# A change to a kernel

A Trainium2 kernel in raw Bass. Each change is traced through the code before it is run; then its result is given, and at the end why.

## The inputs

From the reference program:

~~~python
D_MODEL = 2048
BATCH = 1
SEQ = 256
DEPTH = 1
N_DIFF_HEADS = 8
DIFF_QK_DIM = 64
DIFF_V_DIM = 2 * DIFF_QK_DIM
N_DSA_HEADS = 8
DSA_HEAD_DIM = 128
N_IDX_HEADS = 16
IDX_DIM = 64
INDEX_TOPK = 256
D_FF = ((8 * D_MODEL // 3 + 255) // 256) * 256
ROPE_THETA = 500000.0
ROPE_FRACTION = 4
Q_BLOCK = 128
ADA_CHUNKS = 6
RMS_EPS = 1e-6
DIFF_Q = N_DIFF_HEADS * 2 * DIFF_QK_DIM
DIFF_K = N_DIFF_HEADS * 2 * DIFF_QK_DIM
DIFF_V = N_DIFF_HEADS * DIFF_V_DIM
DSA_Q = N_DSA_HEADS * DSA_HEAD_DIM
DSA_K = DSA_HEAD_DIM
DSA_V = DSA_HEAD_DIM
IDX_Q = N_IDX_HEADS * IDX_DIM
IDX_K = IDX_DIM
IDX_W = N_IDX_HEADS
PROJ_SIZES = (DIFF_Q, DIFF_K, DIFF_V, DSA_Q, DSA_K, DSA_V, IDX_Q, IDX_K, IDX_W)
PROJ_TOTAL = sum(PROJ_SIZES)
MIX_WIDTH = DIFF_V + N_DSA_HEADS * DSA_HEAD_DIM
GRID_W = 64
N_META = 16
EPS = 1e-6
NEG_INF = -1e30
NA_HEADS = 8
NA_HEAD_DIM = 128
NA_WIN_ROWS = 8
NA_WIN_COLS = 16
NA_COL_BLOCK = 16
NA_KEY_COLS = NA_COL_BLOCK + NA_WIN_COLS
MLA_HEADS = 8
MLA_Q_RANK = 512
def setup_inputs(seed=0):
    out = dict(first_inputs(seed))
    for name, value in second_inputs(seed + 1).items():
        if name != "x":
            out[name + "_2"] = value
    return out
def setup_inputs(seed=0):
    import zlib
    import numpy as np
    out = dict(_drawn_inputs(seed))
    spreads = {}
    factors = {'g_ffn_post': 3.429,
     'lambda_q1': 8.0,
     'na_q_g_2': 3.783,
     'na_k_g_2': 3.006,
     'na_meta_bias_2': 11.905,
     'mla_cq_g_2': 4.405,
     'mla_q_g_2': 4.319,
     'mla_k_g_2': 4.763,
     'conv_b_2': 30.433,
     'na_rpb_2': 5.655,
     'na_out_g_2': 2.758,
     'mla_out_g_2': 2.79,
     'ffn_norm_g_2': 4.083}
    for name, (base, spread) in spreads.items():
        noise = np.random.default_rng([zlib.crc32(name.encode()), seed]).standard_normal(out[name].shape)
        drawn = base * np.exp(spread * noise) if base else spread * noise
        out[name] = __import__('jax').numpy.asarray(drawn.astype(out[name].dtype))
    for name, factor in factors.items():
        out[name] = (out[name] * factor).astype(out[name].dtype)
    return out
~~~

## The kernel

This version passes the check below. Parts that the changes do not touch are left out, as marked.

~~~python
import math
from collections import deque
from contextlib import ExitStack
import numpy as np
import concourse.bass as bass
from concourse import mybir
P = 128
F32 = mybir.dt.float32
F32R = mybir.dt.float32r
I32 = mybir.dt.int32
ALU = mybir.AluOpType
ACT = mybir.ActivationFunctionType
# ... lines 13 to 110 left out
    def pe(self, fn, after=(), sig=None):
        return self.put("tensor", fn, after, sig, 1)
    def act(self, fn, after=(), sig=None):
        return self.put("scalar", fn, after, sig, 1)
    def dve(self, fn, after=(), sig=None):
        return self.put("vector", fn, after, sig, 1)
    def pool(self, fn, after=(), sig=None):
        return self.put("gpsimd", fn, after, sig, 1)
    def dma(self, out, src, after=(), sig=None):
# ... lines 120 to 139 left out
    def __init__(self, w, kts, cols, tiles, moving, n, evac, before=None, native=False, later=None, gap=2):
        self.w, self.kts, self.cols, self.tiles = w, kts, cols, tiles
        self.moving, self.n, self.evac, self.before = moving, n, evac, before
# ... lines 143 to 148 left out
def build(nc, io, out_dram):
    with ExitStack() as ctx:
# ... lines 151 to 162 left out
        def alias(name, off, shape, dt=F32):
# ... lines 164 to 207 left out
        free = [[] for _ in range(8)]
# ... lines 209 to 216 left out
        def mul(o, a, b, after=(), sig="dve_seq"):
            return dve(lambda e: e.tensor_tensor(o, a, b, ALU.mult), after, sig)
        def add(o, a, b, after=(), sig="dve_seq"):
            return dve(lambda e: e.tensor_tensor(o, a, b, ALU.add), after, sig)
        def sub(o, a, b, after=(), sig="dve_seq"):
            return dve(lambda e: e.tensor_tensor(o, a, b, ALU.subtract), after, sig)
        def vcopy(o, a, after=(), sig="dve_seq"):
            return dve(lambda e: e.tensor_copy(o, a), after, sig)
        def zero(o, after=(), sig="dve_seq"):
# ... lines 226 to 230 left out
        def stt(o, a, s, op0, b, op1, after=(), sig="dve_seq"):
            return dve(lambda e: e.scalar_tensor_tensor(out=o, in0=a, scalar=s, in1=b, op0=op0, op1=op1), after, sig)
        def add_max(o, a, b, mx, after=(), sig="dve_seq"):
            return dve(lambda e: e.tensor_tensor_reduce(out=o, in0=a, in1=b, scale=1.0, scalar=TAKEN, op0=ALU.add,
                                                        op1=ALU.max, accum_out=mx), after, sig)
        def recip(o, a, after=(), sig="dve_seq"):
            return dve(lambda e: e.reciprocal(o, a), after, sig)
        def acopy(o, a, after=(), sig="act_seq", scale=1.0):
            return act(lambda e: e.activation(o, a, ACT.Copy, scale=scale), after, sig)
        def afn(o, a, f, after=(), sig="act_seq", **kw):
            return act(lambda e: e.activation(o, a, f, **kw), after, sig)
        def mm(o, l, r, start=True, stop=True, after=(), sig=None, shared=False):
            return pe(lambda e: e.matmul(o, l, r, start=start, stop=stop, skip_group_check=shared), after, sig)
        def tr(o, a, k=P, after=(), sig=None):
            return pe(lambda e: e.transpose(o, a, con0[0:k, 0:k]), after, sig)
        bias_dram = nc.dram_tensor("na_bias", (8, 2, P, T), F32, kind="Internal").ap()
        plan = []
        at = {"dma": 0, "conv": 0, "ada": 0, "mm": 0, "slot": 0}
        ring, hi_ring = [], []
        los, adas = deque(), deque()
        user, taken = [None] * len(slot_off), [0] * len(slot_off)
        def take(slots, release):
            slot = min(slots, key=lambda s: taken[s])
            at["slot"] += 1
            taken[slot] = at["slot"]
            before, user[slot] = user[slot], release
            return slot, before
        def place(c, release):
            c["slot"], c["free"] = take(ring, release)
            c["release"] = release
            if c["kind"] == "mm" and not c["group"].native:
                c["hi"], c["hi_free"] = take(hi_ring, release)
            plan.append(c)
        def feed_dma(c):
            for src, o, w, k in c["src"]:
                c["land"] = dma(raw[c["slot"]][:, 0:k, o:o + w], src, [c["free"]], f"land{c['slot']}")
        def feed_conv(c):
            if c["kind"] == "ada":
                adas.extend((c, kk) for kk in range(c["k"]))
                return
            if c["group"].native:
                c["ready"] = c["land"]
                return
            k, w = c["k"], c["width"]
            r, h = raw[c["slot"]][:, 0:k, 0:w], whi[c["hi"]][:, 0:k, 0:w]
            t = acopy(h, r, [c["land"], c["hi_free"]], "w_hi")
            los.append((c, wlo[c["slot"]][:, 0:k, 0:w], r, h, t))
        def feed_adas(n):
            for _ in range(min(n, len(adas))):
                run_ada(*adas.popleft())
        def feed_los():
            while los:
                c, lo, r, h, t = los.popleft()
                c["ready"] = sub(lo, r, h.bitcast(F32), [t], "w_lo")
        def feed_dmas(end):
            while at["dma"] < min(len(plan), end):
                feed_dma(plan[at["dma"]])
                at["dma"] += 1
        def feed(n):
            feed_los()
            feed_adas(len(adas))
            feed_dmas(n + len(slot_off))
            while at["conv"] < len(plan) and at["conv"] <= n + 2 * AHEAD:
                if sum(c["kind"] == "mm" for c in plan[n + 1:at["conv"] + 1]) > AHEAD:
                    break
                feed_conv(plan[at["conv"]])
                at["conv"] += 1
        def plan_mm(group, i):
            kts = group.kts[i * CHUNK_K:(i + 1) * CHUNK_K]
            k = len(kts)
            at["mm"] += 1
            src, o = [], 0
            for lo, hi in group.cols:
                src.append((group.w[:, kts[0]:kts[0] + k, lo:hi], o, hi - lo, k))
                o += hi - lo
            place({"kind": "mm", "group": group, "kts": kts, "k": k, "src": src, "width": o, "first": i == 0,
                   "last": (i + 1) * CHUNK_K >= len(group.kts)}, ("mm_chunk", at["mm"]))
        def chunks_of(group):
            return (len(group.kts) + CHUNK_K - 1) // CHUNK_K
        def plan_group(group, between=None):
            for i in range(chunks_of(group)):
                plan_mm(group, i)
                if between:
                    between()
        def tiled(w):
            return w.rearrange("(k p) n -> p k n", p=P)
        w_ada = tiled(io["w_ada"])
        def plan_ada(g, i):
            at["ada"] += 1
            place({"kind": "ada", "g": g, "k0": i * CHUNK_K, "k": CHUNK_K,
# ... lines 321 to 327 stand in the diff
        m_banks, m_busy, m_given = [M_BANK, T_BANK], [False] * 8, [-9] * 8
        evac_due = [False] * 8
        def spawn(gen, lane=None):
            if lane is None:
                lane = turn[0] % 2
                turn[0] += 1
            lanes[lane].append(gen(lane))
        def lane_step(ln):
            if not lanes[ln]:
                return False
            try:
                return next(lanes[ln][0]) != "wait"
            except StopIteration:
                lanes[ln].popleft()
                return True
        def unit(keys, gen):
            waiting.append((keys, gen))
        def pipe_step(gap):
            step["now"] += 1
            moved = bool(active)
            for g in list(active):
                if next(g, "end") == "end":
                    active.remove(g)
            if waiting and step["now"] - step["last"] >= gap and all(k in tok for k in waiting[0][0]):
                g = waiting.popleft()[1](step["units"])
                step["units"] += 1
                step["last"] = step["now"]
                moved = True
                if next(g, "end") != "end":
                    active.append(g)
# ... lines 358 to 364 stand in the diff
                assert pump(), "side tasks wait for one another"
        def need(*keys):
            while any(k not in tok for k in keys):
                yield "wait"
        def wait_for(*keys):
            while any(k not in tok for k in keys):
                assert pump(), keys
        def take_m():
            yield
            while True:
                for b in m_banks:
                    if not m_busy[b] and not evac_due[b] and step["quarter"] - m_given[b] >= 2:
                        m_busy[b] = True
                        return b
                yield "wait"
        def pipe_banks():
            m_banks[:] = [M_BANK]
            while m_busy[S_BANK] or m_busy[T_BANK]:
                yield
        def give_m(b, *after):
            free[b] = list(after)
            m_busy[b] = False
            m_given[b] = step["quarter"]
        def side(quarter, gap):
            step["quarter"] += 1
            if quarter == 2:
                feed_los()
            feed_adas(ADAS[quarter - 1])
            if quarter % 2:
# ... lines 394 to 401 stand in the diff
                if g.before:
                    g.before()
                while any(evac_due[bank] for bank, _, _ in g.tiles):
                    assert pump(), "an evacuation waits"
            order = [(kk, i) for kk in range(c["k"]) for i in range(len(g.tiles))]
            if c["last"]:
                order.sort(key=lambda o: (o[1], o[0]))
            bank_done, freed = {}, {}
            quarter = 0
            for j, (kk, i) in enumerate(order):
                while 4 * j >= (quarter + 1) * len(order):
                    quarter += 1
                    side(quarter, g.gap)
                bank, off, at_col = g.tiles[i]
                first = c["first"] and kk == 0
                last = c["last"] and kk == c["k"] - 1
                o = ps[bank][:, at_col:at_col + g.n]
                start = first and at_col == 0
                sig = "mm_chunk" if j == len(order) - 1 else ("bank_done" if last else None)
                moving = g.moving(c["kts"][kk])
                hold = [c["ready"]] + (free[bank] if first else []) + moving[-1]
                if g.native:
                    t = mm(o, raw[c["slot"]][:, kk, off:off + P], moving[0], start, last, hold, sig, True)
                else:
                    h = whi[c["hi"]][:, kk, off:off + P]
                    mm(o, h, moving[0], start, False, hold, None, True)
                    mm(o, h, moving[1], False, False, (), None, True)
                    t = mm(o, wlo[c["slot"]][:, kk, off:off + P], moving[0], False, last, (), sig, True)
                if last:
                    bank_done[bank] = t
            if c["last"]:
                for i, (bank, off, at_col) in enumerate(g.tiles):
                    if g.later:
                        evac_due[bank] = True
                        unit(g.later, lambda u, i=i, bank=bank, g=g: g.evac(i, ps[bank], bank_done[bank], bank))
                    else:
                        freed.setdefault(bank, []).extend(g.evac(i, ps[bank][:, at_col:at_col + g.n], bank_done[bank]))
                free_banks(freed)
            side(4, g.gap)
        def free_banks(freed):
            for bank in freed:
                free[bank] = freed[bank]
        def evacuated(bank, *after):
            free[bank] = list(after)
            evac_due[bank] = False
        acc_free, acc_last = [None, None], [[None, None], [None, None]]
        def acc_of(g):
            return g // 4 if g < 8 else g % 2
        acc_due = [False, False]
        late_sums = []
        def run_ada(c, kk):
            g, k = c["g"], c["k0"] + kk
            while k == 0 and acc_due[acc_of(g)]:
                assert pump(), "a sum waits"
            a = acc[acc_of(g)][k % 2][:, :]
            w = raw[c["slot"]][:, kk, :]
            sig = "ada_chunk" if kk == c["k"] - 1 else "dve_seq"
            if k < 2:
                t = ts(a, w, csil[:, k:k + 1], ALU.mult, after=[c["land"], t_csil, acc_free[acc_of(g)]], sig=sig)
            else:
                t = stt(a, w, csil[:, k:k + 1], ALU.mult, a, ALU.add, [c["land"], acc_last[acc_of(g)][k % 2]], sig)
            acc_last[acc_of(g)][k % 2] = t
            if k == KD - 1:
                a, b = acc[acc_of(g)]
                t = add(a[:, :], a[:, :], b[:, :], acc_last[acc_of(g)], "ada_acc")
                acc_due[acc_of(g)] = True
                (late_sums if g >= 20 else lanes[2]).append(column_sums(g, t))
        def column_sums(g, t):
            mb = yield from take_m()
            for j in range(4):
                t1 = mm(ps[mb][:, j * P:(j + 1) * P], acc[acc_of(g)][0][:, j * P:(j + 1) * P], ones, True, True,
                        [t, t_con0] + free[mb], "ada_sum", shared=True)
            acc_free[acc_of(g)], acc_due[acc_of(g)] = t1, False
            yield
            tok["mod", g] = add(mod[:, 4 * g:4 * g + 4], ps[mb][:, :].rearrange("p (j c) -> p j c", j=4)[:, :, 0],
                                vn("b_ada", 4 * g, 4), [t1, t_vec], "mod")
            give_m(mb, tok["mod", g])
            if 4 <= g < 8:
                yield from ada_first(g - 4)
        def run(a, b):
            for n in range(a, b):
                if plan[n]["kind"] == "mm":
                    feed(n)
                    run_mm(plan[n])
# ... lines 486 to 492 stand in the diff
            if addend is None:
                tv = ts(v, total, 1.0 / n, ALU.mult, EPS, ALU.add, after, "rs_v")
            else:
                tv = stt(v, total, 1.0 / n, ALU.mult, addend, ALU.add, after, "rs_v")
            if m is not None:
                give_m(m, tv)
            if read:
                read(tv)
            tl = afn(r, v, ACT.Ln, [tv])
            te = afn(r, r, ACT.Exp, [tl], "rs_e", scale=-0.5)
            yield
            a = mul(t, r, r, [te])
            b = stt(t, t, -0.5, ALU.mult, v, ALU.mult, [a])
            return stt(dst, t, 1.5, ALU.add, r, ALU.mult, [b], sig)
        def t3(w):
            return [tmp[:, j, 0:w] for j in range(3)]
        def sum_squares(src_of, ready_of, count, width, step, dst, n, key, also=()):
            def gen(lane):
                while evac_due[O_BANK]:
                    yield "wait"
                ring = [tok.get(("sqr", i)) for i in range(4)]
                made = {}
                lag = min(step, 2)
                for j in range(count + lag):
                    if j < count:
                        yield from need(*ready_of(j))
                        made[j] = afn(SQR[:, j % 4, 0:width], src_of(j), ACT.Square,
                                      [tok[r] for r in ready_of(j)] + [ring[j % 4]], "sq")
                    k = j - lag
                    if k >= 0:
                        ring[k % 4] = mm(ps[O_BANK][:, 0:width], ones, SQR[:, k % 4, 0:width], k == 0, k == count - 1,
                                         [made[k]] + (free[O_BANK] if k == 0 else []), "sq_sum")
                        tok["sqr", k % 4] = ring[k % 4]
                    if j % step == step - 1 and k < count - 1:
                        yield
                yield from need(*also)
                def read(tv):
                    free[O_BANK] = [tv]
                tok[key] = yield from rsqrt_steps(dst, ps[O_BANK][:, 0:width], n, t3(width),
                                                  [ring[(count - 1) % 4]] + [tok[a] for a in also], read=read)
            return gen
        def ln_exp():
            act(lambda e: e.preload_act_table_set("natural_log_exp_and_others"))
        t_con1 = ("ld_con1", 16)
        t_vec = dma(vec[:, :], io["vecs"], [], "ld_vec")
        t_con0 = dma(con0[:, :], io["con0"], [], "ld_con0")
        R1 = Region(p_off)
        posi = alias("posi", p_off, [P, T], I32)
        OD = alias("OD", p_off, [P, 2, 8, P])
        IQ = R1.new("IQ", [P, 8, T])
        B2H = alias("B2H", R1.off, [P, 8, T], F32R)
        DQ = R1.new("DQ", [P, 8, T])
        B2L = alias("B2L", R1.off, [P, 8, T], F32R)
        DK = R1.new("DK", [P, 8, T])
        DV = R1.new("DV", [P, 2, 8, P])
        SQ = R1.new("SQ", [P, 8, T])
        SK = R1.new("SK", [P, T])
        SV = R1.new("SV", [P, 2, P])
        MI = R1.new("MI", [P, T])
        IKZ = R1.new("IKZ", [P, 2, T])
        SELB = R1.new("SELB", [P, 2, T])
        H = alias("H", R1.off, [P, KD, T])
        BH = R1.new("BH", [P, 8, T], F32R)
        BL = R1.new("BL", [P, 8, T], F32R)
        VRAW = R1.new("VRAW", [P, 4, T])
        sc_a = R1.new("sc_a", [P, T])
        sc_b = R1.new("sc_b", [P, T])
        assert R1.off <= slot_off[SLOTS]
        r = Region(side_off)
        ws = r.new("ws", [P, 2, T])
        we = r.new("we", [P, 2, T])
        kz = [r.new(f"kz{i}", [P, 2, T]) for i in range(2)]
        wa = [r.new(f"wa{i}", [P, T]) for i in range(2)]
        pT = [r.new(f"pT{i}", [P, 2, P]) for i in range(2)]
        wq = r.new("wq", [P, P])
        wt = [[r.new(f"wt{i}{j}", [P, T]) for j in range(2)] for i in range(2)]
        assert r.off <= side_off + SIDE
        t_pos = dma(posi[:, :], io["positions"].partition_broadcast(P), [], "ld_pos")
        t_csil = afn(csil[:, :], vn("c", 0, 16), ACT.Silu, [t_vec], "csil")
        t_kz = [pool(lambda e, i=i: e.memset(kz[i][:, :, :], 0.0), [], "kz_clear") for i in range(2)]
# ... lines 573 to 633 left out
        def evac_rope(tile_of, rot, cos, sin, key, base):
            def evac(i, acc_, done):
                j = base + i
                t = acopy(tile_of(j), acc_[:, 0:T], [done], "proj")
                spawn(rope(tile_of(j), c1(rot), cos, sin, (key, j), t))
# ... lines 639 to 651 left out
        def evac_v(base):
            def evac(i, acc_, done):
                wait_for(("dv", i) if base else "sv")
                t = acopy(VRAW[:, i, :], acc_[:, 0:T], [done, tok.get(("vraw", i))], "proj")
                spawn(to_tokens(VRAW[:, i, :], DV[:, :, base + i, :], ("dv", base + i), t, i))
                return [t]
            return evac
        def evac_misc(i, acc_, done):
            dst = [MI[:, :], SK[:, :], VRAW[:, 0, :]][i]
            t = acopy(dst, acc_[:, 0:T], [done], "proj")
            if i == 0:
                tok["mi"] = t
                spawn(index_keys, 0)
            elif i == 1:
                spawn(rope(dst, c1("rot128"), cos128, sin128, "sk", t), 1)
            else:
                spawn(to_tokens(dst, SV[:, :, :], "sv", t, 0), 1)
# ... lines 669 to 732 left out
                tok["selb", qt] = add(SELB[:, qt, qt * P:nk], SELB[:, qt, qt * P:nk], c1("tri"), [t], "selb")
                yield
        def st(u, i, n=1):
            return small[:, 64 + 16 * (u % 2) + i:64 + 16 * (u % 2) + i + n]
        def transposed(u, a, t, n):
            for k in range(n):
                t1 = tr(ps[T_BANK][:, k * P:(k + 1) * P], a[:, k * P:(k + 1) * P], after=[t] + free[T_BANK], sig="transposed")
            tok["wa", u % 2] = t1
            yield
            t1 = acopy(pT[u % 2][:, 0:n, :], ps[T_BANK][:, 0:n * P].rearrange("p (k d) -> p k d", d=P),
                       [t1, tok.get(("pT", u % 2))], "pT_copy")
            free[T_BANK] = [t1]
            yield
            return t1
        def diff_unit(h, qt):
            def gen(u):
                yield from pipe_banks()
                nk = (qt + 1) * P
                bank = S_BANKS[u % 2]
                if qt == 0:
                    for i in range(2):
                        r = slice(64 * i, 64 * i + 64)
                        tok["kz", h] = acopy(kz[h % 2][r, i, :], DK[r, h, :], [tok["dk", h], t_kz[h % 2], tok.get(("kzf", h % 2))], "kz")
                yield
                yield
                s2 = ps[bank][:, 0:2 * nk].rearrange("p (i k) -> p i k", i=2)
                t = mm(s2, DQ[:, h, qt * P:(qt + 1) * P], kz[h % 2][:, :, 0:nk],
                       after=[tok["dq", h], tok["kz", h]] + free[bank], sig="scores")
                tok["kzf", h % 2] = t
                yield
                mask = con1[:, CON1["tri"] - qt * P:CON1["tri"] + P]
                mx, nm, sm, rc, rl = st(u, 0, 2), st(u, 2, 2), st(u, 4, 2), st(u, 6, 2), st(u, 8)
                e2 = we[:, :, 0:nk]
                for i in range(2):
                    t1 = add_max(ws[:, i, 0:nk], s2[:, i, :], mask, mx[:, i:i + 1], [t, t_con1, tok.get("ws")])
                free[bank] = [t1]
                t1 = ts(nm, mx, -0.125, ALU.mult, after=[t1], sig="row_max")
                yield
                for i in range(2):
                    tok["ws"] = t2 = afn(e2[:, i, :], ws[:, i, 0:nk], ACT.Exp, [t1, tok.get("we")], "exps",
                                         bias=nm[:, i:i + 1], scale=0.125, accum_out=sm[:, i:i + 1])
                yield
                t = recip(rc, sm, [t2])
                t3_ = mul(rl, rc[:, 1:2], nlam, [t, tok["nlam"]])
                a = wa[u % 2][:, 0:nk]
                t = ts(a, e2[:, 0, :], rc[:, 0:1], ALU.mult, after=[t, tok.get(("wa", u % 2))])
                tok["we"] = t = stt(a, e2[:, 1, :], rl, ALU.mult, a, ALU.add, [t, t3_], "probs")
                yield
                yield
                t1 = yield from transposed(u, a, t, qt + 1)
                o = ps[O_BANK][:, 0:P]
                for k in range(qt + 1):
                    t2 = mm(o, pT[u % 2][:, k, :], DV[:, k, h, :], k == 0, k == qt, [t1, tok["dv", h]] + free[O_BANK], "weighed")
                tok["pT", u % 2] = t2
                yield
                t3_ = acopy(OD[:, qt, h, :], o, [t2, tok["selb", 1]], "diff_od")
                tok["od", h, qt] = afn(wq[:, :], o, ACT.Square, [t2], "diff_od", accum_out=small[:, 96 + 8 * qt + h:97 + 8 * qt + h])
                free[O_BANK] = [tok["od", h, qt]]
            return gen
        def diff_out(h0):
            def gen(lane):
                hs = range(h0, h0 + 4)
                yield from need(*[("od", h, qt) for h in hs for qt in range(2)])
                def v(o):
                    return small[:, o:o + 16].rearrange("p (t h) -> p t h", t=2)[:, :, h0:h0 + 4]
                t = yield from rsqrt_steps(v(160), v(96), P, [v(112), v(128), v(144)],
                                           [tok["od", h, qt] for h in hs for qt in range(2)])
                for h in hs:
                    for qt in range(2):
                        i = 160 + 8 * qt + h
                        t1 = acopy(OD[:, qt, h, :], OD[:, qt, h, :], [t], "diff_on", scale=small[:, i:i + 1])
                    mb = yield from take_m()
                    for qt in range(2):
                        t2 = tr(ps[mb][:, qt * P:(qt + 1) * P], OD[:, qt, h, :], after=[t1] + free[mb], sig="transposed")
                    t2 = acopy(BH[:, h, :], ps[mb][:, 0:T], [t2, tok["gd"]], "bd_hi", scale=gd)
                    yield
                    tok["bd", h] = stt(BL[:, h, :], ps[mb][:, 0:T], gd, ALU.mult, BH[:, h, :].bitcast(F32), ALU.subtract,
                                       [t2], "bd_lo")
                    give_m(mb, tok["bd", h])
            return gen
# ... lines 813 to 818 stand in the diff
                t = mm(s, SQ[:, h, qt * P:(qt + 1) * P], SK[:, 0:nk], after=[tok["sq", h], tok["sk"]] + free[bank], sig="scores")
                yield
                mx, nm, sm, rc = st(u, 0), st(u, 1), st(u, 2), st(u, 3)
                t1 = add_max(ws[:, 0, 0:nk], s, SELB[:, qt, 0:nk], mx, [t, tok["selb", qt], tok.get("ws")])
                free[bank] = [t1]
                t1 = ts(nm, mx, -DSA_SCALE, ALU.mult, after=[t1], sig="row_max")
                yield
                tok["ws"] = t2 = afn(we[:, 0, 0:nk], ws[:, 0, 0:nk], ACT.Exp, [t1, tok.get("we")], "exps", bias=nm,
                                     scale=DSA_SCALE, accum_out=sm)
                yield
                t = recip(rc, sm, [t2])
                a = wa[u % 2][:, 0:nk]
                tok["we"] = t = ts(a, we[:, 0, 0:nk], rc, ALU.mult, after=[t, tok.get(("wa", u % 2))], sig="probs")
                yield
                yield
                t1 = yield from transposed(u, a, t, qt + 1)
                o = ps[O_BANK][:, 0:P]
                for k in range(qt + 1):
                    t2 = mm(o, SV[:, k, :], pT[u % 2][:, k, :], k == 0, k == qt, [t1, tok["sv"]] + free[O_BANK], "weighed")
                tok["pT", u % 2] = t2
                hi, lo = B2H[:, h, qt * P:(qt + 1) * P], B2L[:, h, qt * P:(qt + 1) * P]
                t3_ = acopy(hi, o, [t2], "b2_hi")
                yield
                tok["b2", h, qt] = sub(lo, o, hi.bitcast(F32), [t3_], "b2_lo")
                free[O_BANK] = [tok["b2", h, qt]]
            return gen
        w_in = tiled(io["w_in"])
        all_k = list(range(KD))
        full = [(b, P * b, 0) for b in range(4)]
        turn3 = [0]
        def two_banks():
            a = turn3[0]
            turn3[0] += 2
            return [((a + b // 2) % 3, P * b, T * (b % 2)) for b in range(4)]
        def from_h(k):
            wait_for(("h", k))
            return AH[:, k, 0:T], AL[:, k, 0:T], [tok["h", k]]
        def from_h32(k):
            wait_for(("h32", k))
            return H[:, k, :], [tok["h32", k]]
        def iq_of(j):
            return IQ[:, j, :]
        g_iq0 = Group(w_in, all_k, [(4352, 4864)], two_banks(), from_h32, T, evac_rope(iq_of, "rot64", cos64, sin64, "iq", 0), native=True)
        g_misc = Group(w_in, all_k, [(5328, 5456), (4096, 4352)], [(3, 0, 0), (4, 128, 0), (4, 256, T)], from_h32, T, evac_misc, native=True)
        def w_in_group(c0, evac, native=False):
            return Group(w_in, all_k, [(c0, c0 + 512)], two_banks(), from_h32 if native else from_h, T, evac, native=native)
        g_iq1 = w_in_group(4864, evac_rope(iq_of, "rot64", cos64, sin64, "iq", 4), True)
        def dq_group(i):
            return w_in_group(512 * i, evac_rope(lambda j: DQ[:, j, :], "rot64", cos64, sin64, "dq", 4 * i), i == 0)
        def dk_group(i):
            return w_in_group(1024 + 512 * i, evac_rope(lambda j: DK[:, j, :], "rot64", cos64, sin64, "dk", 4 * i), i == 0)
        def sq_group(i):
            return w_in_group(3072 + 512 * i, evac_rope(lambda j: SQ[:, j, :], "rot128", cos128, sin128, "sq", 4 * i))
        def hook(group, fn):
            inner = group.before
            def before():
                if inner:
                    inner()
                fn()
            group.before = before
            return group
        END0, END1, IN_SQR = range(SLOTS, SLOTS + 3)
        ring[:] = [*range(SLOTS), END0]
        for g in range(4):
            for i in range(2 * KD // CHUNK_K):
                plan_ada(g + 4 * (i // 8), i % 8)
                if g and i in (4, 6, 8, 10):
                    plan_mm([g_misc, g_iq0][i % 4 // 2], 2 * (g - 1) + (i > 6))
        for i in range(4):
            plan_mm([g_misc, g_iq0][i % 2], 6 + i // 2)
        stage_b = len(plan)
        ring[:] = [*range(SLOTS), END0, IN_SQR]
        rest_ada = [(g, i) for g in range(8, 20) for i in range(KD // CHUNK_K)]
        def one_ada():
            if rest_ada:
                plan_ada(*rest_ada.pop(0))
        plan_group(g_iq1, one_ada)
        late = [dq_group(0), dk_group(0), w_in_group(2048, evac_v(0)), dq_group(1), dk_group(1), w_in_group(2560, evac_v(4)),
                sq_group(0), sq_group(1)]
        hook(late[0], lambda: spawn(index_scores, 0))
        for h in range(8):
            for qt in range(2):
                unit([("dq", h), ("dk", h), ("dv", h), ("selb", 1)], diff_unit(h, qt))
# ... lines 902 to 909 stand in the diff
            plan_group(g, one_ada)
        w_o = tiled(io["w_o"])
        def from_b(k):
            if k < 8:
                wait_for(("bd", k))
                return BH[:, k, :], BL[:, k, :], [tok["bd", k]]
            wait_for(("b2", k - 8, 0), ("b2", k - 8, 1))
            return B2H[:, k - 8, :], B2L[:, k - 8, :], [tok["b2", k - 8, 0], tok["b2", k - 8, 1]]
        def evac_o1(c):
            def evac(i, acc_, done):
                tok["mix1", 4 * c + i] = acopy(MIX[:, 4 * c + i, 0:T], acc_[:, 0:T], [done], "mix1")
                return [tok["mix1", 4 * c + i]]
            return evac
        def evac_o2(c):
            def evac(i, acc_, done):
                n = 4 * c + i
                tok["mix", n] = add(MIX[:, n, 0:T], acc_[:, 0:T], MIX[:, n, 0:T], [done, tok["mix1", n]], "mix")
                return [tok["mix", n]]
            return evac
        def start_o2():
            spawn(sum_squares(lambda k: MIX[:, k, 0:T], lambda k: [("mix", k)], KD, T, 2, rsA[:, 0:T], D, "r_mix"), 1)
        for half in range(2):
            ring[:] = [*range(5), END0] + ([] if half else [IN_SQR])
            for c in range(4):
                g = Group(w_o, list(range(8 * half, 8 * half + 8)), [(512 * c, 512 * c + 512)], two_banks(), from_b, T,
                          [evac_o1, evac_o2][half](c), start_o2 if half and c == 0 else None)
                plan_group(g, one_ada)
        while rest_ada:
            one_ada()
        user[END1] = plan[-1]["release"]
        ring[:] = [*range(5), END0, END1]
        R2 = Region(p_off)
        CH = R2.new("CH", [P, 24, T], F32R)
        CL = R2.new("CL", [P, 24, T], F32R)
        FFB = R2.new("FFB", [P, KD, T])
        assert R2.off <= slot_off[SLOTS + 1]
        r = Region(side_off)
        FU = r.new("FU", [P, 1, T])
        FA = r.new("FA", [P, 2, T])
        G = r.new("G", [P, 4, 260])
        SG = r.new("SG", [P, 4, T])
        CV = r.new("CV", [P, 2, T])
        MT = r.new("MT", [P, KD, NM])
        assert r.off <= side_off + SIDE
        def start_ffn1():
            wait_for("r_mix", *[("mod", g) for g in range(8, 20)])
            spawn(x1_tiles, 0)
            spawn(sum_squares(lambda k: X[:, k, 0:T], lambda k: [("x1", k)], KD, T, 1, rsB[:, 0:T], D, "rs1"), 1)
        def residual_tiles(Y, width, rs, ga, gs, name, key, after):
            t2 = None
            for k in range(KD + 1):
                if k < KD:
                    y = Y[:, k, 0:width]
                    t = mul(y, y, rs[:, 0:width], after)
                if k:
                    j = k - 1
                    tok[key, j] = stt(AL[:, j, 0:T], X[:, j, 0:T], gs[:, j:j + 1], ALU.mult, AH[:, j, 0:T].bitcast(F32),
                                      ALU.subtract, [t2], "m_lo")
                if k < KD:
                    tok[name, k] = stt(X[:, k, 0:T], y, ga[:, k:k + 1], ALU.mult, X[:, k, 0:T], ALU.add, [t], name)
                    t2 = acopy(AH[:, k, 0:T], X[:, k, 0:T], [tok[name, k]], "m_hi", scale=gs[:, k:k + 1])
                    yield
        def x1_tiles(lane):
            ga, gsf = fold[:, 16:32], fold[:, 32:48]
            ta = mul(ga, mod[:, 32:48], vn("g_attn_post", 0, 16), [tok["mod", g] for g in range(8, 20)])
            tg = stt(gsf, mod[:, 64:80], 1.0, ALU.add, vn("g_ffn_pre", 0, 16), ALU.mult)
            for j in (T, T + 1):
                t = acopy(AH[:, :, j], mod[:, 48:64], [tok["mod", 15]], "m_hi")
                sub(AL[:, :, j], mod[:, 48:64], AH[:, :, j].bitcast(F32), [t], "m_lo")
            yield from residual_tiles(MIX, T, rsA, ga, gsf, "x1", "m1", [tok["r_mix"], ta, tg])
            tok["ld_meta"] = dma(MT[:, :, :], io["metaT"], [], "ld_meta")
            tok["ld_mb"] = dma(MB[:, :, :], io["na_meta_bias"].partition_broadcast(P), [], "ld_mb")
            tok["con2"] = dma(con2[:, :], io["con2"], [tok["x1", KD - 1]], "ld_con2")
            expand_bias()
        def from_m1(k):
            wait_for(("m1", k))
            return AH[:, k, 0:NQ2], AL[:, k, 0:NQ2], [tok["m1", k]]
        def sc(i):
            return small[:, 176 + i:177 + i]
        def gate_unit1(i, acc_, done, bank):
# ... lines 990 to 1059 left out
        def gate_sums():
            lanes[2].extend(late_sums)
            late_sums.clear()
        def ffn1_down2():
            gate_sums()
            ln_exp()
            spawn(meta_tokens, 1)
            spawn(sum_squares(lambda k: FFB[:, k, :], lambda k: [("ff", k)], KD, T, 2, rsA[:, 0:T], D, "r_ff", ["rs2m"]), 1)
# ... lines 1068 to 1109 left out
        def start_b2():
# ... lines 1111 to 1118 left out
            spawn(x2_tiles, 0)
            spawn(sum_squares(lambda k: X[:, k, 0:T], lambda k: [("x2", k)], KD, T, 1, rsB[:, 0:T], D, "rs2"), 1)
# ... lines 1121 to 1132 left out
        def evac_ckv(i, acc_, done):
            wait_for("rs2")
            if i == 2:
                tok["kpe"] = mul(KR[:, :], acc_[:, 0:L], rsB[:, :], [done, tok["rs2"], tok["x2", KD - 1]], "kpe")
                spawn(pe_keys, 1)
# ... lines 1138 to 1142 left out
            if i == 1:
                spawn(sum_squares(lambda k: CK[:, k, :], lambda k: [("ck32", k)], 2, L, 2, RCK[:, :], 256, "rck", ["con2"]), 0)
            return [tok["ck32", i]]
        def evac_cq(i, acc_, done):
# ... lines 1147 to 1150 left out
            if i == 3:
                spawn(sum_squares(lambda k: CQ[:, k, :], lambda k: [("cq32", k)], 4, NQ2, 2, rsA[:, 0:NQ2], 512, "rcq"), 0)
# ... lines 1153 to 1177 left out
        def evac_qup(c):
            def evac(i, acc_, done):
# ... lines 1180 to 1183 left out
                if c == 2:
                    spawn(mla_q(i), 0)
                return [tok[key]]
            return evac
        def evac_kvup(c):
            def evac(i, acc_, done):
                wait_for("rck")
                h = 4 * (c % 2) + i
                if c < 2:
                    wait_for("rcq")
                    tok["kn32", h] = mul(KN[:, h, :], acc_[:, 0:L], RCK[:, :], [done, tok["rck"]], "kvup")
                    spawn(mla_k(h), 2)
                    if h == 7:
                        spawn(out_norm(rsA[:, 0:NQ2], "r_mla", [("bm", hh, 1) for hh in range(8)], SSA), 2)
# ... lines 1198 to 1200 left out
                spawn(tokens2(o, VB, h, ("vb", h), t, h), 1)
# ... lines 1202 to 1359 left out
        def evac_ka(c):
            def evac(i, acc_, done):
                h = 4 * c + i
                t = mul(KA[:, h, :], acc_[:, 0:L], rsB[:, :], [done], "ka32")
                spawn(na_normed(KA[:, h, :], L, v1("na_k_g"), ("ka", h), t))
                return [t]
            return evac
        def evac_qa(c):
            def evac(i, acc_, done):
# ... lines 1369 to 1371 left out
                spawn(na_normed(QA[:, h, :], NQ2, fold[:, 94:95], ("qa", h), t))
                if h == 7:
                    spawn(out_norm(rsB[:, 0:NQ2], "r_na", [("bn", hh, 1) for hh in range(8)], SSB), 2)
                return [t]
            return evac
        def evac_va(c):
            def evac(i, acc_, done):
# ... lines 1379 to 1381 left out
                spawn(tokens2(SQR[:, i, :], VA, h, ("va", h), t, i), 1)
# ... lines 1383 to 1461 left out
        def start_out2():
            pad("bn", BNH, BNL)
            spawn(sum_squares(lambda k: X[:, k, :], lambda k: [("x3", k)], KD, NQ2, 2, rsA[:, 0:NQ2], D, "rs3"), 1)
# ... lines 1465 to 1542 left out
        spawn(tables, 1)
        spawn(sum_squares(lambda k: X[:, k, 0:T], lambda k: [("x", k)], KD, T, 4, rsA[:, 0:T], D, "rx", ["ln_exp"]), 0)
# ... lines 1545 to 1608 left out
~~~

## The check

Each version is built for the chip and then run in the instruction-level simulator with its race detector on. The run must end, and the outputs must be finite and agree with the reference within bounds. A version can fail by a data race, a semaphore race, a deadlock, NaN or inf, wrong values, a read of memory that it has not written, or a refusal by the build. The simulator fills memory that was never written with NaN and refuses most reads of bytes that still belong to an earlier tile.

## Change 1, to the kernel above

~~~diff
--- before.py
+++ after.py
@@ -321,7 +321,7 @@
                    "src": [(w_ada[:, i * CHUNK_K:(i + 1) * CHUNK_K, g * CHUNK_W:(g + 1) * CHUNK_W], 0, CHUNK_W, CHUNK_K)]},
                   ("ada_chunk", at["ada"]))
         tok = {}
-        lanes = [deque(), deque(), deque()]
+        lanes = [deque() for _ in range(4)]
         turn = [0]
         waiting, active = deque(), deque()
         step = {"now": 0, "last": -9, "units": 0, "quarter": 0}
@@ -358,7 +358,7 @@
             return moved
         def pump():
             step["quarter"] += 1
-            moved = [pipe_step(1)] + [lane_step(ln) for ln in range(3)]
+            moved = [pipe_step(1)] + [lane_step(ln) for ln in range(4)]
             return any(moved) or step["quarter"] - max(m_given) <= 2
         def drain():
             while any(lanes) or waiting or active:
@@ -394,8 +394,8 @@
                 lane_step(0)
                 return
             pipe_step(gap)
-            lane_step(1)
-            lane_step(2)
+            for ln in range(1, 4):
+                lane_step(ln)
         def run_mm(c):
             g = c["group"]
             if c["first"]:
@@ -486,7 +486,7 @@
                 elif n < stage_b:
                     feed(n)
                     step["quarter"] += 1
-                    for ln in range(3):
+                    for ln in range(4):
                         lane_step(ln)
         def rsqrt_steps(dst, total, n, bufs, after, sig="rstd", addend=None, m=None, read=None):
             v, r, t = bufs
@@ -813,6 +813,8 @@
         DSA_SCALE = float(P) ** -0.5
         def dsa_unit(h, qt):
             def gen(u):
+                yield
+                yield
                 nk = (qt + 1) * P
                 bank = S_BANKS[u % 2]
                 s = ps[bank][:, 0:nk]
@@ -902,8 +904,8 @@
         for h in range(8):
             for qt in range(2):
                 unit([("sq", h), "sk", "sv", ("selb", 1)], dsa_unit(h, qt))
-        hook(late[3], lambda: spawn(diff_out(0), 0))
-        hook(late[6], lambda: spawn(diff_out(4), 0))
+        hook(late[3], lambda: spawn(diff_out(0), 3))
+        hook(late[6], lambda: spawn(diff_out(4), 3))
         for g in late:
             if not g.native:
                 ring[:], hi_ring[:] = [*range(5), END0, IN_SQR], range(5, 9)
~~~

### Trace

1. Hunks in order.
 - `lanes` grows from three deques to four. No buffer is touched.
 - `pump` steps lanes 0 to 3.
 - `side`, on even quarters, steps lanes 1, 2, 3 after `pipe_step`. Lane 0 keeps the odd quarters.
 - `run`, in the early stage, steps four lanes.
 - `dsa_unit` gets two empty yields before its first instruction. This touches the timing of S_BANKS, T_BANK, O_BANK, `ws`, `we`, `wa`, `pT` and `small`.
 - `diff_out(0)` and `diff_out(4)` move from lane 0 to lane 3. Their storage is OD, BH, BL, `small` 96..175 and the M bank.

2. Is lane number 3 used as an index? `spawn` runs `lanes[lane].append(gen(lane))`. `wt` has only two lane-sized entries, so `wt[3]` would be out of range. The body of `diff_out` never reads `lane`: it uses `v(96)`, `v(112)`, `v(128)`, `v(144)`, `v(160)`, all in `small`. `lanes[3]` exists. Closed.

3. Is lane 3 stepped everywhere and drained? `side`, `pump` and early `run` all reach it, and `drain` tests `any(lanes)`. The consumer `from_b(k)` calls `wait_for(("bd", k))`, which pumps all four lanes.

4. Stages of a unit. Diff: 0 kz, 1 empty, 2 scores, 3 row max, 4 exp, 5 recip and probs, 6 empty, 7 transposes, 8 pT copy, 9 weighed, 10 OD. DSA previously had scores at 0. With two yields it has scores at 2, max 3, exp 4, probs 5, transposes 7, copy 8, weighed plus `b2_hi` 9, `b2_lo` 10. The two kinds are now aligned.

5. Why this matters: sq ropes sent to lane 0 formerly sat behind `diff_out(4)`, which needs od of head 7. They now run freely, so a DSA unit can start just behind the last diff unit. The closest spacing is one tick (`pipe_step(1)` in `pump`). Units are stepped oldest first, and a new one is started after them.
 - T_BANK: diff(7,1) at stage 8 emits the pT copy and sets `free[T_BANK]`. In the same tick dsa(0,0) at stage 7 emits `tr` with that list. Ordered.
 - O_BANK: diff stage 10 sets `free[O_BANK]`, then dsa stage 9 waits on it.
 - `ws`: old stage 4 sets `tok["ws"]` before new stage 3 uses it. `we`: old stage 5 before new stage 4.
 - Two units apart, sharing u%2: the old `free[bank]` is set at stage 3, and the new scores at stage 2 come one tick later. `wa`: old transposes at 7 set the token, new probs at 5 fall in the same tick but later. `pT`: old weighed at 9, new copy at 8 one tick later.

6. `small` slots differ between kinds: diff has mx 0-1, nm 2-3, sm 4-5, rc 6-7, rl 8; DSA has mx 0, nm 1, sm 2, rc 3. DSA u+2 writes nm (slot 1) on DVE at its stage 3, when diff u is at stage 5. The old mx 1 was read by `ts` on DVE, and the old exp waited for that `ts`. The old recip waited for the exp and was issued before on the same strict FIFO. DSA sm (2) is written by the DSA exp on ACT, which waits for its `row_max` `ts`; that `ts` is issued on DVE after the old recip, which had waited for the old exps that read nm 2. DSA rc (3) is written by recip after `[t2]`, a later ACT token. Every writer follows the old reader.

7. Aliases under the earlier DSA start. B2H lies on DQ and B2L on DK. dsa(0,0) writes B2H[:,0] on ACT after its `weighed` token. The last readers of DQ[:,0] are diff scores on PE, issued long before, and the Trainium skill states that matmuls complete in program order. B2L[:,0] is written by DVE after `t3_`, an ACT token that follows every kz copy from DK head 0. Units leave `waiting` in FIFO order, so all diff units are launched before any DSA unit. For h=7, the kz copy of DK[7] is on ACT at diff stage 0, also well before. No hazard.

8. OD lies on IQ. OD writes still wait on `tok["selb", 1]`. BH and BL lie exactly on H (8+8 tiles over KD=16). The last readers of H are the matmuls of the native groups through `late[1]`. `diff_out(0)` is hooked at `late[3]`; BH's copy waits for `t2`, a PE transpose issued after those matmuls, and BL's write waits for a still later ACT token. Moving lanes does not put it ahead of the hook.

9. M bank contention. Could `diff_out` hold it while blocked? Between `take_m` and `give_m` there is one plain `yield`; the next step gives it back. Lanes 1, 2, 3 step in turn, and `m_busy[b] = True` is set at once, so no two own the bank. `give_m` stores `tok["bd", h]`, which the next owner waits for through `free[mb]`. Delay of another lane is possible, though finite, since each task ends. `pump` returns true during the two-quarter cooldown. The `assert pump()` lines therefore hold.

10. Did lane 0's order supply a token? `diff_out` reads `tok["gd"]`; its maker is in left-out lines. `diff_out` passes `need(("od", ...))` only after `selb 1`, that is after most of `index_scores` in lane 0, so earlier lane-0 work is still ahead. Two `diff_out` tasks stay serial in lane 3, with columns h0..h0+3 disjoint anyway.

11. Semaphore names `rs_v`, `rs_e`, `transposed`, `bd_hi` each stay on one engine in the printed calls. These tokens are made at emission, so interleaving only renumbers them, and an instruction can wait only on one of them already emitted. No cycle arises from them.

12. O_BANK against `sum_squares` for `r_mix`: its first matmul needs `("mix", 0)`, which needs the half-1 group, whose `from_b` waits for every b2 token of all eight heads; the last is set in the same step as `free[O_BANK]`. The two-tick delay is absorbed. The unguarded MT DMA falls at words 3344 to 3600 of the side region, over `wt` (3200 to 4224), not over unit buffers, which end at 3200.

13. `pipe_banks` may stall the first diff unit and shrink its spacing to the second. Freed ropes in lane 0 could alter which bank is busy then, but the first unit's own dq, dk, dv tasks are queued before or without `diff_out(0)`; T_BANK leaves `m_banks` at that moment. A collapse would need a particular schedule that the printed lines do not show.

14. Weighing: no certain fault appears. The riskiest new access is the overlap of the first DSA units with the last diff units on T_BANK and O_BANK; `free[T_BANK] = [t1]` and `free[O_BANK] = [tok["od", h, qt]]`, with the two yields aligning stages, close it. The forecast is a pass, with residual doubt in the hidden rope and index code.

Verdict before the run: it passes the check (chance of passing: 86 in 100).

### Result

The version passed the check.

## Why change 1 passed

A near version failed with a data race:

~~~text
RaceCondition: Single-core race (core 0)
READ(ws_135) without proper synchronization with prior op WRITE(ws_135) which is DVE instruction #726, but this READ is only synchronized with DVE instructions through #725.
Prior Instruction I-7871 : DVE TENSOR_TENSOR_REDUCE_ADD_MAX wait:S[selb]>=1 out=[dt.float32@ws_135_set:[[512, 128], [1, 128]], dt.float32@small_58_set+64:[[208, 128], [1, 1]]] in=[dt.float32@ps3_set:[[512, 128], [1, 128]], dt.float32@SELB_128_set:[[512, 128], [1, 128]], -300000000000000000000000000000000000000, 1] isa_opcode=174 verify=True op_name=TENSOR_TENSOR_REDUCE_ADD_MAX rd1_en=True subdim=0 shape=CustomDveShape.TTSS imm2=0.0 row=1 perf_max=0 stateful=False 
[cut]
~~~

From that version to this one:

~~~diff
--- before.py
+++ after.py
@@ -814,4 +814,6 @@
         def dsa_unit(h, qt):
             def gen(u):
+                yield
+                yield
                 nk = (qt + 1) * P
                 bank = S_BANKS[u % 2]
~~~

It holds because both unit kinds now write `ws` at stage 3 and read it in the exp at stage 4. Units start at least one tick apart and `pipe_step` steps the oldest first. The last diff unit therefore sets `tok["ws"]` in its exp before the first DSA unit's `add_max` takes that token. The two bare `yield` lines at the top of `dsa_unit` give this alignment.

Without them DSA reaches `add_max` at stage 1, against stage 3 for diff. The blamed write reads `SELB_128` and `ps3` over 128 columns, so it is a DSA unit with qt 0, likely the first. It is DVE #726, and the read is covered only through #725. That fits a start two ticks behind diff(7,1): diff emits its two `add_max` and the `row_max` `ts`, then DSA overwrites `ws` in the same tick, waiting on an older exp. For `ws`, diff's exp one tick later has only `t1` to wait for. The message does not name the reader; diff(7,1)'s exp is likely.

The passing kernel also had the short DSA prefix. There `diff_out(4)` on lane 0 needs every `od` of heads 4 to 7, and the head-0 sq rope likely queued behind it, so no diff unit was still open. The lane change removes that cover. The deciding rule, that a token must follow the last reader, comes from code and message.

On a chip. No chip run of this version is shown, and a pass in the simulator leaves that open.

The trace in hindsight. The forecast was right. Steps 4 and 5 decided it: the stage counts recount correctly, and "`ws`: old stage 4 sets `tok["ws"]` before new stage 3 uses it" is the protection the near run confirms. Step 5 also saw that lane 0 formerly held back the sq ropes. Step 14 ranked T_BANK and O_BANK as the riskiest; the near version failed first on `ws`, though the two yields it cites are the cure. Step 10 rested partly on the left-out maker of `tok["gd"]`, step 11 on printed calls only, and step 13 on a guess about schedules. The pass settles these for this schedule in the simulator.

To carry over. When a task moves to another lane and lets two kinds of pipelined unit overlap, count the stages at which each kind takes and sets every shared token, for the smallest start spacing. A younger unit must not take a buffer's token before the older one has set it.
